# A change to a kernel

A Trainium2 kernel in raw Bass. Each change is traced through the code before it is run; then its result is given, and at the end why.

## The inputs

From the reference program:

~~~python
D_MODEL = 1024
BATCH = 1
SEQ = 256
DEPTH = 2
HEAD_DIM = 64
MOBA_HEADS = 8
MOBA_BLOCK = 256
MOBA_TOPK = 3
SB_HEADS = 8
MLA_HEADS = 8
MLA_Q_LORA = 256
MLA_KV_LORA = 128
MLA_NOPE = 64
MLA_ROPE = 32
MLA_V = 64
MLA_QK = MLA_NOPE + MLA_ROPE
ROPE_THETA = 500000.0
PARTIAL_ROT = HEAD_DIM // 4
Q_BLOCK = 128
D_FF = 2816
N_BRANCH = 3
BRANCH_W = 512
N_SUB = 3
EPS = 1e-6
MOBA_W = MOBA_HEADS * HEAD_DIM
SB_W = SB_HEADS * HEAD_DIM
SPLIT_1 = 3 * MOBA_W
SPLIT_2 = SPLIT_1 + 3 * SB_W
SPLIT_3 = SPLIT_2 + MLA_Q_LORA
SPLIT_4 = SPLIT_3 + MLA_KV_LORA
SPLIT_5 = SPLIT_4 + MLA_ROPE
N_IN = SPLIT_5 + N_BRANCH * D_MODEL
CHUNK = 64
N_MIXERS = 2
N_LAYERS_A = (DEPTH + 1) // 2
N_LAYERS_B = DEPTH // 2
A_HEADS = 8
A_HEAD_DIM = 64
A_V_DIM = 2 * A_HEAD_DIM
T5_BUCKETS = 32
T5_MAX_DIST = 1024
B_HEADS = 16
B_HEAD_DIM = D_MODEL // B_HEADS
LEFT_CHUNKS = 8
BAND = (LEFT_CHUNKS + 1) * CHUNK
MAX_REL = 256
N_EXPERTS = 16
N_GROUPS = 4
E_PER_GROUP = N_EXPERTS // N_GROUPS
TOPK_GROUPS = 1
def setup_inputs(seed=0):
    out = dict(first_inputs(seed))
    for name, value in second_inputs(seed + 1).items():
        if name != "x":
            out[name + "_2"] = value
    return out
def setup_inputs(seed=0):
    import zlib
    import numpy as np
    out = dict(_drawn_inputs(seed))
    spreads = {}
    factors = {'mla_q_norm': 3.23,
     'ada_b_2': 4.241,
     'norm_mix_g_2': 8.0,
     'norm_ffn_g_2': 3.979,
     't5_bias_2': 3.646,
     'a_q_gain_2': 8.0,
     'a_k_gain_2': 8.0,
     'a_lambda_2': 3.836,
     'a_subln_g_2': 8.0,
     'b_q_gain_2': 8.0,
     'b_k_gain_2': 8.0,
     'b_rel_bias_2': 8.0}
    for name, (base, spread) in spreads.items():
        noise = np.random.default_rng([zlib.crc32(name.encode()), seed]).standard_normal(out[name].shape)
        drawn = base * np.exp(spread * noise) if base else spread * noise
        out[name] = __import__('jax').numpy.asarray(drawn.astype(out[name].dtype))
    for name, factor in factors.items():
        out[name] = (out[name] * factor).astype(out[name].dtype)
    return out
~~~

## The kernel

This version passes the check below. Parts that the changes do not touch are left out, as marked.

~~~python
from contextlib import ExitStack
import math
import numpy as np
import concourse.bass as bass
from concourse import mybir
F32 = mybir.dt.float32
F32R = mybir.dt.float32r
ACT = mybir.ActivationFunctionType
ALU = mybir.AluOpType
AX = mybir.AxisListType.X
P = 128
S = 256
NT = S // P
D = 1024
KT = D // P
DEPTH = 2
FF = 2816
HD = 64
# ... lines 19 to 24 left out
EXP, EF = 16, 512
GROUPS = 4
BAND_CHUNK = 64
EPS = 1e-6
# ... lines 29 to 34 stand in the diff
UW = 768
UC = UW // P
UNITS = NVEC * D // UW
FIRST_UNITS = 3 * D // UW
SLICES = 4
# ... lines 40 to 42 left out
MOE_BLOCKS = EXP * EF // BLK
PROJ_W = 6 * 512 + QL + KVL + ROPE
Y_COL = (0, 1536, 512)
MQ, MK = 512, 2048
def mla_value_col(h):
# ... lines 48 to 54 stand in the diff
    _at += _w
N_CONST = _at
VEC = {}
_at = 0
for _name, _w in (("c", KT), ("c_2", KT), ("ada_b", NVEC * KT), ("pre", NSUB * KT), ("post", DEPTH * 3 * KT),
                  ("q_norm", DEPTH * 2), ("kv_norm", DEPTH), ("a_q", 1), ("a_k", 1), ("subln", 1), ("b_q", 1), ("b_k", 1)):
# ... lines 61 to 63 left out
def make_plan():
# ... lines 65 to 76 left out
        which = "ab"[l]
# ... lines 78 to 83 left out
    at = dict.fromkeys(kinds, 0)
    plan = []
    for step in steps:
# ... lines 87 to 97 left out
        }
        if kind == "ffn":
# ... lines 100 to 106 stand in the diff
                used.update(sq=2, hn=1)
        elif kind == "resid":
            used = dict(req=NT if step[1] < 6 else 0)
        elif kind == "soft":
            h = 16 if step[1] == "band" else 8
            used = dict(sc=h, mx=h, pr=h, u=h, ov=h)
        elif kind == "backT":
            used = dict(u=4, th=4, tf=4) if step[1] == "subln" else dict(u=4, th=4)
        else:
            used = uses[kind]
        for name, c in used.items():
# ... lines 118 to 153 stand in the diff
    return n0 + 6 * e + (6 if e < EXP - 1 else 4) + h
def ffn_order(start, units):
# ... lines 156 to 161 left out
def build(nc, wstream, ada_stream, xin, const_in, vec_in, bgate_in, lam_in, rbias_in, t5_in, t5hot_in, rel_in, rw_in, out):
# ... lines 163 to 168 left out
    with ExitStack() as ctx:
        def sb(name, shape, dt=F32):
            return ctx.enter_context(nc.sbuf_tensor(name, shape, dt))
        def sem(name):
            return ctx.enter_context(nc.semaphore(name))
        stage = sb("stage", [P, STAGES, CW])
        w_hi = sb("w_hi", [P, PARTS, CW], F32R)
# ... lines 176 to 194 stand in the diff
        tf_at = nc.sbuf_base
        tf = sb("tf", [P, 2, 512])
        prob = tok[:, :, 512:896]
        probT = pair[:].rearrange("p a t c -> p a (t c)")[:, :, 0:384]
# ... lines 199 to 209 stand in the diff
        vec = sb("vec", [P, N_VEC])
        mod = sb("mod", [P, NVEC, KT])
# ... lines 212 to 222 left out
        rw = sb("rw", [P, KT * EXP])
        rw_hi = sb("rw_hi", [P, KT * EXP], F32R)
# ... lines 225 to 231 stand in the diff
        rt = sb("rt", [P, 8, NT * EXP])
        t5 = sb("t5", [32, 8])
# ... lines 234 to 236 left out
        acc = ctx.enter_context(nc.psum_tensor("acc", [P, 4, 512], F32))
        gu = ctx.enter_context(nc.psum_tensor("gu", [P, 2, 512], F32))
        tr = ctx.enter_context(nc.psum_tensor("tr", [P, 2, 512], F32))
        h_banks = [acc[:, j, :] for j in range(4)] + [gu[:, j, :] for j in range(2)]
        landed = [sem(f"landed{i}") for i in range(STAGES)]
        chunk_ready = sem("chunk_ready")
        hi_ready = sem("hi_ready")
        pe_used = sem("pe_used")
        tr_full = sem("tr_full")
        tr_free = sem("tr_free")
        th_ready = sem("th_ready")
        tf_ready = sem("tf_ready")
        sg_ready = sem("sg_ready")
        hid_ready = sem("hid_ready")
# ... lines 251 to 285 left out
        h_full = sem("h_full")
        h_ready = sem("h_ready")
# ... lines 288 to 293 stand in the diff
        t5_sb = sem("t5_sb")
        t5_st = sem("t5_st")
# ... lines 296 to 300 left out
        def cst(name):
            return const[:, CONST[name][0]:CONST[name][1]]
        def col(name, i):
            return vec[:, VEC[name][0] + i:VEC[name][0] + i + 1]
        ident, flip, ones, tri = cst("ident"), cst("flip"), cst("ones"), cst("tri")
# ... lines 306 to 401 left out
        def _(act):
            ups = 0
            def hi(n, i=0, rounds=1):
                act.wait_ge(landed[n % STAGES], 16 * (n // STAGES + 1) + 16 * rounds * i)
                act.wait_ge(pe_used, n + 1 + STAGES * rounds * i)
                act.activation(w_hi[:, n % PARTS, :], stage[:, n % STAGES, :], ACT.Copy).then_inc(hi_ready, 1)
            def ahead(n):
                if n < n_chunks:
                    hi(n)
                    hi(n + 1)
# ... lines 412 to 447 left out
            def ffn(b, nb, units):
# ... lines 449 to 451 left out
                def silu(g, i=0):
                    act.wait_ge(pe_used, n_b(g) + 1 + PARTS + STAGES * i)
                    if not isinstance(i, int) or g >= 1:
                        act.wait_ge(hid_ready, g0 + g + 2 * i)
                    act.activation(pair[:, 0], gu[:, :, 0:BLK], ACT.Silu).then_inc(sg_ready, 1)
# ... lines 457 to 473 left out
                    block_(2 + peeled, i)
                silu(nb - 1)
# ... lines 476 to 533 stand in the diff
                def silu(g, i=0):
                    act.wait_ge(pe_used, moe_up_at(n0, g // 2, g % 2) + 2 + PARTS + 6 * i)
                    if not isinstance(i, int) or g:
                        act.wait_ge(hid_ready, g0 + g + 2 * i)
                    act.activation(pair[:, 0], gu[:, :, 0:BLK], ACT.Silu).then_inc(sg_ready, 1)
                def turn_hi(g, i=0):
                    act.wait_ge(tr_full, u0 + g + 1 + 2 * i)
                    dst = yT_hi[:, 2 * (g % 2):2 * (g % 2) + 2, :].rearrange("p a s -> p (a s)")
                    act.activation(dst, tr[:, (u0 + g) % 2, :], ACT.Copy).then_inc(th_ready, 1)
                def second(e, i=0):
                    hi(moe_up_at(n0, e, 1), i)
# ... lines 545 to 550 stand in the diff
                    hi(up0, i)
                    silu(1, i)
# ... lines 553 to 571 left out
            for step, b in plan:
# ... lines 573 to 580 left out
                    ffn(b, step[2], True)
                elif kind == "ffn":
# ... lines 583 to 594 stand in the diff
                        mean_square(b, t, acc[:, 2 * t:2 * t + 2, :].rearrange("p a c -> p (a c)"), NT + t)
                elif kind == "proj":
                    blocks = step[1]
                    def evac(j):
                        act.wait_ge(pe_used, b["n"] + 2 * j + 2 + PARTS)
                        w = 512 if j < 6 else PROJ_W - 6 * 512
                        act.activation(proj[:, :, 512 * j:512 * j + w], acc[:, 2 * (j % 2):2 * (j % 2) + 2, 0:w],
                                       ACT.Copy).then_inc(ev_ready, 1)
# ... lines 603 to 661 left out
                elif kind == "merge":
# ... lines 663 to 678 left out
                    for j in range(6):
# ... lines 680 to 685 left out
                        if j % 2 == 0:
                            for r in range(2):
                                u = b["u"] + j + r
                                act.wait_ge(tr_full, u + 1)
                                d = yT_hi[:, 2 * r:2 * r + 2, :].rearrange("p a s -> p (a s)")
                                act.activation(d, tr[:, u % 2, :], ACT.Copy).then_inc(th_ready, 1)
                    ahead(b["n"] + 18)
                    sigmoid(5)
                elif kind == "backT":
                    take_hi(b, 4, hT_hi, step[1] != "subln")
# ... lines 696 to 702 stand in the diff
                elif kind == "route":
                    act.wait_ge(tr_full, b["u"] + 1)
                    act.activation(tf[0:EXP, 0, 0:S], tr[0:EXP, b["u"] % 2, 0:S], ACT.Exp, scale=-1.0).then_inc(th_ready, 1)
                    for j in range(8):
                        act.wait_ge(h_full, 8 * step[1] + j + 1)
                        part, t, half = j // 4, j // 2 % 2, j % 2
                        act.activation((h_hi, h_lo)[part][:, t, half * 512:(half + 1) * 512], h_banks[j % 6],
                                       ACT.Copy).then_inc(h_ready, 1)
        @block.vector
        def _(dve):
# ... lines 713 to 719 left out
            def lo(n, i=0, rounds=1):
                dve.wait_ge(hi_ready, n + 1 + STAGES * rounds * i)
                dve.tensor_tensor(w_lo[:, n % PARTS, :], stage[:, n % STAGES, :], w_hi[:, n % PARTS, :].bitcast(F32),
                                  ALU.subtract).then_inc(chunk_ready, 1)
            def ahead(n):
                if n < n_chunks:
                    lo(n)
                    lo(n + 1)
            def flat(ap):
                return ap.rearrange("p a b -> p (a b)")
# ... lines 730 to 828 left out
            def ffn(b, k, nb):
# ... lines 830 to 833 left out
                def silu(g, i=0):
                    dve.wait_ge(sg_ready, g0 + g + 1 + 2 * i)
                    dve.tensor_tensor(hid, sg, gu[:, :, BLK:2 * BLK], ALU.mult).then_inc(hid_ready, 1)
# ... lines 837 to 874 left out
                lo(n0 + 3 * nb - 1)
                turn_lo(nb - 1)
# ... lines 877 to 958 stand in the diff
                def hidden(g, i=0):
                    dve.wait_ge(sg_ready, g0 + g + 1 + 2 * i)
                    for t in range(NT):
                        at = slice(g // 2, g // 2 + 1) if isinstance(i, int) else bass.ds(i + g // 2, 1)
                        ins = dve.scalar_tensor_tensor(pair[:, 1, t, :], pair[:, 0, t, :], gates[:, t, at],
                                                       gu[:, t, BLK:2 * BLK], ALU.mult, ALU.mult)
                    ins.then_inc(hid_ready, 1)
                def turn_lo(g, i=0):
                    dve.wait_ge(th_ready, th0 + g + 1 + 2 * i)
                    at = slice(2 * (g % 2), 2 * (g % 2) + 2)
                    dve.tensor_tensor(flat(yT_lo[:, at, :]), tr[:, (u0 + g) % 2, :], flat(yT_hi[:, at, :]).bitcast(F32),
                                      ALU.subtract).then_inc(tr_free, 1)
                def second(e, i=0):
                    lo(moe_up_at(n0, e, 1), i)
                    hidden(2 * e, i)
# ... lines 974 to 979 stand in the diff
                    lo(up0, i)
                    hidden(1, i)
# ... lines 982 to 1015 left out
            for step, b in plan:
# ... lines 1017 to 1030 left out
                    ffn(b, step[1], step[2])
                elif kind == "ffn":
# ... lines 1033 to 1045 stand in the diff
                    for t in range(NT):
                        a = flat(acc[:, 2 * t:2 * t + 2, :])
# ... lines 1048 to 1173 left out
                        dve.scalar_tensor_tensor(prob[:, s, :], gu[:, s, 0:384], HD ** -0.5, cst("strict"),
                                                 ALU.mult, ALU.add).then_inc(s_free, 1)
# ... lines 1176 to 1241 left out
                elif kind == "backT":
                    if step[1] == "subln":
                        take_lo(b, 4, hT_hi, hT_lo, lambda c: (col("subln", 0), 0.8, ALU.mult))
                    else:
                        take_lo(b, 4, hT_hi, hT_lo)
                elif kind == "out":
# ... lines 1248 to 1254 stand in the diff
                        v = proj[:, t, 0:2048].rearrange("p (h e) -> p h e", e=HD)
                        f = rs[:, 32 * t:32 * t + 32].unsqueeze(2).to_broadcast([P, 32, HD])
# ... lines 1257 to 1325 left out
        def _(pe):
            def mm3(dst, l_hi, l_lo, r_hi, r_lo, start, stop, signal=None):
                ins = pe.matmul(dst, l_hi, r_hi, start=start, stop=False, skip_group_check=True)
                if signal is not None:
                    ins.then_inc(signal, 1)
                pe.matmul(dst, l_hi, r_lo, start=False, stop=False, skip_group_check=True)
                return pe.matmul(dst, l_lo, r_hi, start=False, stop=stop, skip_group_check=True)
            def chunk_wait(n, i=0, rounds=1):
                pe.wait_ge(chunk_ready, n + 1 + STAGES * rounds * i)
# ... lines 1335 to 1365 left out
            def gate_row(b, u):
                for r in range(2):
                    pe.wait_ge(tf_ready, b["tf"] + r + 1)
                    pe.wait_ge(tr_free, u + r + 1)
                    pe.matmul(tr[:, (u + r) % 2, :], ones, tf[:, (b["tf"] + r) % 2, :], start=True,
                              stop=True).then_inc(tr_full, 1)
            def ffn(b, nb, k=None):
# ... lines 1373 to 1375 left out
                def up(n, half, g, i=0):
                    if half == 0:
                        pe.wait_ge(hid_ready, g0 + g + 2 * i)
                    columns(n, lambda t: gu[:, t, :], 4 * half, 4, half == 0, half == 1, i=i)
                def turn_hidden(g, i=0):
                    hid = pair[:, 1]
                    pe.wait_ge(hid_ready, g0 + g + 1 + 2 * i)
                    turn(u_of(g), [hid[:, t, c * P:(c + 1) * P] for c in range(2) for t in range(NT)], i, per_turn)
                def down(n, g, first=False, last=False, i=0):
                    pe.wait_ge(tr_free, u_of(g) + 1 + 2 + per_turn * i)
                    rows(n, lambda k, t: tuple(v[:, (2 * k + t) * P:(2 * k + t + 1) * P] for v in (hid_hi, hid_lo)),
                         first, last, i)
# ... lines 1388 to 1411 left out
                turn_hidden(nb - 1)
                if k is not None:
# ... lines 1414 to 1538 stand in the diff
                    g = 2 * e + j
                    if not isinstance(i, int) or g:
                        pe.wait_ge(hid_ready, g0 + g + 2 * i)
# ... lines 1542 to 1544 left out
                def turn_hidden(g, i=0):
                    pe.wait_ge(hid_ready, g0 + g + 1 + 2 * i)
                    turn(u0 + g, [pair[:, 1, t, c * P:(c + 1) * P] for c in range(2) for t in range(NT)], i, 2)
                def down(e, h, i=0):
# ... lines 1549 to 1580 left out
            def small_mm(dst, lhs, rhs, start=True, stop=True):
                return pe.matmul(dst, lhs, rhs, start=start, stop=stop, skip_group_check=True)
# ... lines 1583 to 1601 left out
            for step, b in plan:
                kind = step[0]
                if kind == "norm":
                    pe.wait_ge(src_ready, b["src"] + 1)
# ... lines 1606 to 1609 left out
                    ffn(b, step[2], step[1])
                elif kind == "ffn":
# ... lines 1612 to 1618 stand in the diff
                        pe.wait_ge(tr_full, b["u"] + 2 + MOE_BLOCKS)
                        pe.nop().then_inc(tr_full, MOE_TURNS - MOE_BLOCKS - 2)
# ... lines 1621 to 1823 left out
def constants():
    c = np.zeros((P, N_CONST), np.float32)
    def put(name, v):
        c[:, CONST[name][0]:CONST[name][1]] = np.asarray(v, np.float32).reshape(P, -1)
# ... lines 1828 to 1830 left out
    put("ones", np.ones((P, P)))
# ... lines 1832 to 1837 stand in the diff
    put("strict", np.where(np.concatenate([keep, np.ones((P, P), bool), keep], 1), 0.0, -BIG))
# ... lines 1839 to 1845 left out
    put("rank", np.tile(np.arange(EXP, 0, -1), (P, NT)))
    put("grank", np.tile(np.arange(GROUPS, 0, -1), (P, NT)))
# ... lines 1848 to 1855 left out
    at = 0
# ... lines 1857 to 1860 left out
        kt, width = block.shape[1], block.shape[2]
# ... lines 1862 to 1877 left out
    def col_blocks(m, width=512):
        for half in range(2):
# ... lines 1880 to 1896 left out
    for l, which in enumerate("ab"):
# ... lines 1898 to 1919 left out
    def put(name, *parts):
        cols = np.concatenate([np.asarray(p).reshape(-1, P).T for p in parts], 1)
        v[:, VEC[name][0]:VEC[name][1]] = cols
# ... lines 1923 to 1930 left out
    for name, src in (("a_q", "a_q_gain_2"), ("a_k", "a_k_gain_2"), ("b_q", "b_q_gain_2"), ("b_k", "b_k_gain_2")):
# ... lines 1932 to 1953 left out
~~~

## The check

Each version is built for the chip and then run in the instruction-level simulator with its race detector on. The run must end, and the outputs must be finite and agree with the reference within bounds. A version can fail by a data race, a semaphore race, a deadlock, NaN or inf, wrong values, a read of memory that it has not written, or a refusal by the build. The simulator fills memory that was never written with NaN and refuses most reads of bytes that still belong to an earlier tile.

## Change 1, to the kernel above

~~~diff
--- before.py
+++ after.py
@@ -29,6 +29,7 @@
 BIG = 1e30
 BLK = 256
 CW = 2048
+SLOTS = 64
 STAGES = 6
 PARTS = 3
 NVEC = DEPTH * 9 + DEPTH * 6
@@ -48,7 +49,7 @@
     return (MQ if h < 4 else MK) + NH * QK_C + (h % 4) * HD
 CONST = {}
 _at = 0
-for _name, _w in (("ident", P), ("flip", P), ("ones", P), ("tri", P), ("before", P), ("slots", P), ("causal", 384), ("strict", 384), ("chunked", 384),
+for _name, _w in (("ident", P), ("flip", P), ("ones", P), ("tri", P), ("before", P), ("slots", P), ("twin", SLOTS), ("causal", 384), ("strict", 384), ("chunked", 384),
                   ("cos_p", NT * 8), ("sin_p", NT * 8), ("cos_m", NT * 16), ("sin_m", NT * 16),
                   ("rank", NT * EXP), ("grank", NT * GROUPS)):
     CONST[_name] = (_at, _at + _w)
@@ -100,7 +101,7 @@
             nb = step[2]
             used = dict(n=3 * nb, u=nb + 2 + (0 if step[3] else FFN_UNITS), th=nb, tf=2, hid=nb)
             if step[3]:
-                used.update(u=MOE_TURNS, th=MOE_HIGHS)
+                used.update(u=MOE_TURNS)
         elif kind == "proj":
             used = dict(n=2 * step[1], ev=step[1])
             if step[1] == 6:
@@ -118,36 +119,33 @@
             at[name] += c
     plan.append((("end",), dict(at)))
     return plan
-PAIRS = EXP // 2
-PAIRS = EXP // 2
+QUADS = EXP // 4
 def moe_events():
-    tr_at, high_at = {}, {}
-    def event(*what, high=True):
+    tr_at = {}
+    def event(*what):
         tr_at[what] = len(tr_at)
-        if high:
-            high_at[what] = len(high_at)
-    def tail(p):
-        event("pick", p, high=False)
-        event("weight", p, high=False)
-    for r in range(KT):
+    for r in range(4):
         event("g", 0, r)
-    tail(0)
     for e in range(EXP + 1):
-        rounds = [("g", e // 2 + 1, 4 * (e % 2) + r) for r in range(4)] if e < EXP - 2 else []
         if e:
-            event("hid", e - 1)
+            event("turn", e - 1)
             event("y", e - 1, 0)
             event("y", e - 1, 1)
-        for r in rounds:
-            event(*r)
-        if rounds and e % 2:
-            tail(e // 2 + 1)
-    return tr_at, high_at
-MOE_TR, MOE_HIGH = moe_events()
+        for what in moe_extra(e):
+            event(*what)
+    return tr_at
+def moe_extra(e):
+    if e == EXP:
+        return []
+    q, i = e // 4, e % 4
+    extra = [("pick", 0, 0), ("pick", 0, 1), ("weight", 0)] if e == 0 else []
+    if q + 1 < QUADS:
+        extra.append(("g", q + 1, i))
+        if i:
+            extra.append(("weight", q + 1) if i == 3 else ("pick", q + 1, i - 1))
+    return extra
+MOE_TR = moe_events()
 MOE_TURNS = 2 + len(MOE_TR)
-MOE_HIGHS = len(MOE_HIGH)
-PAIR_TR = MOE_TR["hid", 2] - MOE_TR["hid", 0]
-PAIR_HIGH = MOE_HIGH["hid", 2] - MOE_HIGH["hid", 0]
 def moe_up_at(n0, e, j):
     return n0 + 2 * j if e == 0 else n0 + 6 * e - 2 + 4 * j
 def moe_down_at(n0, e, h):
@@ -176,19 +174,26 @@
         w_lo = sb("w_lo", [P, PARTS, CW], F32R)
         x = sb("x_tok", [P, NT, D])
         tok = sb("tok", [P, NT, D])
+        hT_at = nc.sbuf_base
         hT_hi = sb("hT_hi", [P, KT, S], F32R)
         hT_lo = sb("hT_lo", [P, KT, S], F32R)
+        pickT = nc.alloc_sbuf_tensor_at("pickT", [P, 2, 4, 2 * P], F32R, offset=hT_at)
+        y_parts = [[nc.alloc_sbuf_tensor_at(f"y{part}{h}", [P, 512], F32R, offset=hT_at + KT * S * 4 + (2 * h + i) * 2048)
+                    for i, part in enumerate(("hi", "lo"))] for h in range(2)]
         proj_at = nc.sbuf_base
         proj = sb("proj", [P, NT, PROJ_W])
         h_hi = nc.alloc_sbuf_tensor_at("h_hi", [P, NT, D], F32R, offset=proj_at)
         h_lo = nc.alloc_sbuf_tensor_at("h_lo", [P, NT, D], F32R, offset=proj_at + NT * D * 4)
-        pick = nc.alloc_sbuf_tensor_at("pick", [P, NT, 2 * P], F32R, offset=proj_at + 2 * NT * D * 4)
-        g_lo = nc.alloc_sbuf_tensor_at("g_lo", [P, KT, S], F32R, offset=proj_at + 2 * NT * (D + P) * 4)
+        pick = nc.alloc_sbuf_tensor_at("pick", [P, NT, 4, 2, SLOTS], F32R, offset=proj_at + 2 * NT * D * 4)
+        yT_at = nc.sbuf_base
         yT_hi = sb("yT_hi", [P, 4, S], F32R)
         yT_lo = sb("yT_lo", [P, 4, S], F32R)
+        sgT = nc.alloc_sbuf_tensor_at("sgT", [P, 4 * SLOTS], F32, offset=yT_at)
+        hidT = nc.alloc_sbuf_tensor_at("hidT", [P, 4 * SLOTS], F32, offset=yT_at + 4 * SLOTS * 4)
         qk_at = nc.sbuf_base
         qk = sb("qk", [P, 16, S])
-        g_hi = nc.alloc_sbuf_tensor_at("g_hi", [P, KT, S], F32R, offset=qk_at)
+        got = [nc.alloc_sbuf_tensor_at(f"got{j}", [P, KT, 4 * SLOTS], F32, offset=qk_at + j * KT * 4 * SLOTS * 4)
+               for j in range(2)]
         pair = sb("pair", [P, 2, NT, BLK])
         hid_hi = yT_hi[:, 0:2, :].rearrange("p a s -> p (a s)")
         hid_lo = yT_lo[:, 0:2, :].rearrange("p a s -> p (a s)")
@@ -199,11 +204,7 @@
         mixp = tf[:, 0, 0:384]
         bias_in = proj[:, :, 3072:3456]
         rope_t = pair[:, 0].rearrange("p t c -> p (t c)").rearrange("p (i w) -> p i w", i=4)
-        pickT = nc.alloc_sbuf_tensor_at("pickT", [P, 2, 4 * P], F32R, offset=qk_at + KT * S * 4)
-        pickg = qk[:, 12:14, :]
-        y1 = nc.alloc_sbuf_tensor_at("y1", [P, 2, 512], F32R, offset=tf_at)
-        y_parts = (tuple(v[:, 2:4, :].rearrange("p a s -> p (a s)") for v in (yT_hi, yT_lo)), (y1[:, 0, :], y1[:, 1, :]))
-        gathered = ((hT_hi, hT_lo), (g_hi, g_lo))
+        both = pair[:].rearrange("p a t c -> p a (t c)")
         ada_stage = proj[:].rearrange("p t c -> p (t c)")[:, 0:SLICES * 2 * UW].rearrange("p (q c) -> p q c", q=SLICES)
         ada_acc = qk[:, 0:6, :].rearrange("p a s -> p (a s)").rearrange("p (b c) -> p b c", b=2)
         const = sb("const", [P, N_CONST])
@@ -225,7 +226,7 @@
         rw_lo = sb("rw_lo", [P, KT * EXP], F32R)
         rbias = sb("rbias", [P, EXP])
         gates = sb("gates", [P, NT, EXP])
-        slot_w = sb("slot_w", [P, 2, 2])
+        slot_w = sb("slot_w", [P, 2, 4])
         rank = sb("rank", [P, NT, EXP])
         fullest = sb("fullest", [P, 1])
         fullest_i = sb("fullest_i", [P, 1], mybir.dt.int32)
@@ -288,6 +289,7 @@
         sent_ready = sem("sent_ready")
         count_ready = sem("count_ready")
         pick_ready = sem("pick_ready")
+        both_ready = sem("both_ready")
         rwhi_ready = sem("rwhi_ready")
         rw_ready = sem("rw_ready")
         t5_mm = sem("t5_mm")
@@ -476,58 +478,32 @@
                 hi(n0 + 3 * nb - 1)
                 turn_hi(nb - 1, u_of(nb - 1))
                 ahead(n0 + 3 * nb)
-            def moe(b):
-                n0, g0 = b["n"], b["hid"]
-                u0 = b["u"] + 2
-                def silu(e, j, i=0):
-                    g = 2 * e + j
-                    act.wait_ge(pe_used, moe_up_at(n0, e, j) + 2 + PARTS + 24 * i)
-                    if not isinstance(i, int) or g >= 2:
-                        act.wait_ge(hid_ready, g0 + g - 1 + 8 * i)
-                    act.activation(pair[:, 0, j, :], gu[:, j, 0:BLK], ACT.Silu).then_inc(sg_ready, 1)
-                def high(what, dst, width=512, i=0):
-                    u = u0 + MOE_TR[what]
-                    act.wait_ge(tr_full, u + 1 + 2 * PAIR_TR * i)
-                    act.activation(dst, tr[:, u % 2, 0:width], ACT.Copy).then_inc(th_ready, 1)
-                def gather_hi(p, r, i=0):
-                    high(("g", p, r), gathered[p % 2][0][:, r, :], S, i)
-                def expert(e, i=0):
-                    rounds = [(e // 2 + 1, 4 * (e % 2) + r) for r in range(4)] if e < EXP - 2 else []
-                    up1, next0 = moe_up_at(n0, e, 1), moe_up_at(n0, e + 1, 0)
+            def moe(b, l):
+                n0, u0 = b["n"], b["u"] + 2
+                def copy_both(e, j):
+                    act.wait_ge(chunk_ready, moe_up_at(n0, e, j) + 2)
+                    act.activation(both[:, j, :], gu[:, j, :], ACT.Copy).then_inc(both_ready, 1)
+                def silu(e):
+                    u = u0 + MOE_TR["turn", e]
+                    act.wait_ge(tr_full, u + 1)
+                    act.activation(sgT[:], tr[:, u % 2, 0:4 * SLOTS], ACT.Silu).then_inc(sg_ready, 2)
+                def y_high(e, h):
+                    u, q = u0 + MOE_TR["y", e, h], e // 4
+                    if e % 4 == 0 and h == 0:
+                        act.wait_ge(tr_free, u0 + MOE_TR["weight", q] + 1 + 2)
+                    act.wait_ge(tr_full, u + 1)
+                    act.activation(y_parts[h][0][:], tr[:, u % 2, :], ACT.Copy,
+                                   scale=slot_w[:, q % 2, e % 4:e % 4 + 1]).then_inc(th_ready, 1)
+                for e in range(EXP + 1):
                     if e:
-                        silu(e - 1, 1, i)
-                        hi(moe_down_at(n0, e - 1, 0), i, 4)
-                        high(("hid", e - 1), hid_hi, i=i)
-                        hi(moe_down_at(n0, e - 1, 1), i, 4)
-                    hi(up1, i, 4)
-                    silu(e, 0, i)
+                        copy_both(e - 1, 1)
+                        silu(e - 1)
+                    if e < EXP:
+                        copy_both(e, 0)
                     if e:
-                        high(("y", e - 1, 0), y_parts[0][0], i=i)
-                    hi(up1 + 1, i, 4)
-                    if e:
-                        high(("y", e - 1, 1), y_parts[1][0], i=i)
-                    if e < EXP - 1:
-                        hi(next0, i, 4)
-                    for r in rounds[:2]:
-                        gather_hi(*r, i)
-                    if e < EXP - 1:
-                        hi(next0 + 1, i, 4)
-                    for r in rounds[2:]:
-                        gather_hi(*r, i)
-                for r in range(KT):
-                    gather_hi(0, r)
-                expert(0)
-                expert(1)
-                with act.Fori(0, (PAIRS - 2) // 2) as i:
-                    for e in range(2, 6):
-                        expert(e, i)
-                expert(EXP - 2)
-                expert(EXP - 1)
-                silu(EXP - 1, 1)
-                high(("hid", EXP - 1), hid_hi)
-                for h in range(2):
-                    hi(moe_down_at(n0, EXP - 1, h))
-                    high(("y", EXP - 1, h), y_parts[h][0])
+                        y_high(e - 1, 0)
+                        y_high(e - 1, 1)
+                act.nop().then_inc(hi_ready, 3 * MOE_BLOCKS)
                 ahead(n0 + 3 * MOE_BLOCKS)
             def moe_dense(b):
                 n0, g0, u0 = b["n"], b["hid"], b["u"] + 2
@@ -545,6 +521,8 @@
                     silu(2 * e, i)
                     turn_hi(2 * e, i)
                     hi(moe_up_at(n0, e, 1) + 1, i)
+                hi(n0)
+                hi(n0 + 1)
                 second(0)
                 with act.Fori(0, EXP - 1) as i:
                     up0 = moe_up_at(n0, 1, 0)
@@ -583,12 +561,11 @@
                     l = (step[1] - 3 * DEPTH) // 2
                     act.wait_ge(count_ready, l + 1)
                     most = act.value_load(fullest_i[0:1, 0:1], min_val=0, max_val=S)
-                    with act.If(most <= P):
-                        moe(b)
+                    with act.If(most <= SLOTS):
+                        moe(b, l)
                     with act.Else():
                         moe_dense(b)
-                        act.wait_ge(th_ready, b["th"] + MOE_BLOCKS)
-                        act.nop().then_inc(th_ready, MOE_HIGHS - MOE_BLOCKS)
+                        act.nop().then_inc(both_ready, 2 * EXP)
                 elif kind == "resid" and step[1] < 6:
                     for t in range(NT):
                         act.wait_ge(pe_used, b["n"] + PARTS) if t else act.wait_ge(half_done, step[1] + 1)
@@ -696,7 +673,8 @@
                 elif kind == "out":
                     for c in range(2, 4):
                         hi(b["n"] + c)
-                    ahead(b["n"] + 4)
+                    if step[1] < 3 * DEPTH:
+                        ahead(b["n"] + 4)
                 elif kind == "out_norm":
                     act.wait_ge(o_free, b["ov"])
                     act.activation(tok[:], proj[:, :, 0:D], ACT.Square, scale=128 ** -0.5).then_inc(sq_ready, 1)
@@ -877,82 +855,51 @@
                 take_unit(nb - 1)
                 ahead(n0 + 3 * nb)
             def moe(b, k, l):
-                n0, g0, th0 = b["n"], b["hid"], b["th"]
+                n0, th0 = b["n"], b["th"]
                 u0 = b["u"] + 2
-                def select(p, i=0):
-                    for e in range(2):
-                        at = slice(2 * p + e, 2 * p + e + 1) if isinstance(i, int) else bass.ds(4 * i + 2 * p + e, 1)
+                def select(q):
+                    places = cst("slots")[:, 0:SLOTS].unsqueeze(1).to_broadcast([P, 2, SLOTS])
+                    for j in range(4):
                         for t in range(NT):
-                            dst = slice(e * P, (e + 1) * P)
-                            dve.tensor_scalar(pick[:, t, dst], cst("slots"), rank[:, t, at], None, ALU.is_equal)
-                            ins = dve.tensor_scalar(pickg[:, t, dst], cst("slots"), rank[:, t, at], gates[:, t, at],
-                                                    ALU.is_equal, ALU.mult)
+                            ins = dve.tensor_scalar(pick[:, t, j, :, :], places, rank[:, t, 4 * q + j:4 * q + j + 1], None,
+                                                    ALU.is_equal)
                     ins.then_inc(pick_ready, 1)
-                def gather_lo(p, r, i=0):
-                    u = u0 + MOE_TR["g", p, r]
-                    dve.wait_ge(th_ready, th0 + MOE_HIGH["g", p, r] + 1 + 2 * PAIR_HIGH * i)
-                    dve.tensor_copy(gathered[p % 2][1][:, r, :], tr[:, u % 2, S:2 * S]).then_inc(tr_free, 1)
-                def gather_end(p, i=0):
-                    for what, dst in (("pick", pickT[:, p % 2, :]), ("weight", slot_w[:, p % 2, :])):
-                        u = u0 + MOE_TR[what, p]
-                        dve.wait_ge(tr_full, u + 1 + 2 * PAIR_TR * i)
-                        dve.tensor_copy(dst, tr[:, u % 2, 0:dst.shape[-1]]).then_inc(tr_free, 1)
-                def hidden(e, j, i=0):
-                    dve.wait_ge(sg_ready, g0 + 2 * e + j + 1 + 8 * i)
-                    if j == 0:
-                        dve.wait_ge(tr_free, u0 + MOE_TR["weight", e // 2] + 1 + 2 + 2 * PAIR_TR * i)
-                    dve.scalar_tensor_tensor(pair[:, 1, j, :], pair[:, 0, j, :], slot_w[:, e // 2 % 2, e % 2:e % 2 + 1],
-                                             gu[:, j, BLK:2 * BLK], ALU.mult, ALU.mult).then_inc(hid_ready, 1)
-                def low(what, hi_, dst, i=0):
+                def take(what, dst):
                     u = u0 + MOE_TR[what]
-                    dve.wait_ge(th_ready, th0 + MOE_HIGH[what] + 1 + 2 * PAIR_HIGH * i)
-                    dve.tensor_tensor(dst, tr[:, u % 2, :], hi_.bitcast(F32), ALU.subtract).then_inc(tr_free, 1)
-                def expert(e, i=0):
-                    rounds = [(e // 2 + 1, 4 * (e % 2) + r) for r in range(4)] if e < EXP - 2 else []
-                    up1, next0 = moe_up_at(n0, e, 1), moe_up_at(n0, e + 1, 0)
+                    dve.wait_ge(tr_full, u + 1)
+                    dve.tensor_copy(dst, tr[:, u % 2, 0:dst.shape[-1]]).then_inc(tr_free, 1)
+                def gathered(q, i):
+                    take(("g", q, i), flat(got[q % 2][:, 2 * i:2 * i + 2, :]))
+                def extra(e):
+                    for what in moe_extra(e):
+                        if what[0] == "g":
+                            if what[2] == 0:
+                                select(what[1])
+                            gathered(*what[1:])
+                        elif what[0] == "pick":
+                            _, q, x = what
+                            take(what, flat(pickT[:, q % 2, 2 * x:2 * x + 2, :]))
+                        else:
+                            take(what, slot_w[:, what[1] % 2, :])
+                def hidden(e):
+                    u = u0 + MOE_TR["turn", e]
+                    dve.wait_ge(sg_ready, b["hid"] + 2 * (e + 1))
+                    dve.tensor_tensor(hidT[:], sgT[:], tr[:, u % 2, 4 * SLOTS:8 * SLOTS], ALU.mult).then_inc(tr_free, 1)
+                def y_low(e, h):
+                    u, q = u0 + MOE_TR["y", e, h], e // 4
+                    dve.wait_ge(th_ready, th0 + 2 * e + h + 1)
+                    dve.scalar_tensor_tensor(y_parts[h][1][:], tr[:, u % 2, :], slot_w[:, q % 2, e % 4:e % 4 + 1],
+                                             y_parts[h][0][:].bitcast(F32), ALU.mult, ALU.subtract).then_inc(tr_free, 1)
+                gate_row(b, k, b["u"], lambda: select(0))
+                for i in range(4):
+                    gathered(0, i)
+                for e in range(EXP + 1):
                     if e:
-                        hidden(e - 1, 1, i)
-                    if rounds and e % 2 == 0:
-                        select(e // 2 + 1, i)
-                    if e:
-                        lo(moe_down_at(n0, e - 1, 0), i, 4)
-                        low(("hid", e - 1), hid_hi, hid_lo, i)
-                        lo(moe_down_at(n0, e - 1, 1), i, 4)
-                    lo(up1, i, 4)
-                    if e:
-                        low(("y", e - 1, 0), *y_parts[0], i)
-                    hidden(e, 0, i)
-                    if e:
-                        low(("y", e - 1, 1), *y_parts[1], i)
-                    lo(up1 + 1, i, 4)
-                    for r in rounds[:2]:
-                        gather_lo(*r, i)
-                    if e < EXP - 1:
-                        lo(next0, i, 4)
-                    for r in rounds[2:3]:
-                        gather_lo(*r, i)
-                    if e < EXP - 1:
-                        lo(next0 + 1, i, 4)
-                    for r in rounds[3:]:
-                        gather_lo(*r, i)
-                    if rounds and e % 2:
-                        gather_end(e // 2 + 1, i)
-                gate_row(b, k, b["u"], lambda: select(0))
-                for r in range(KT):
-                    gather_lo(0, r)
-                gather_end(0)
-                expert(0)
-                expert(1)
-                with dve.Fori(0, (PAIRS - 2) // 2) as i:
-                    for e in range(2, 6):
-                        expert(e, i)
-                expert(EXP - 2)
-                expert(EXP - 1)
-                hidden(EXP - 1, 1)
-                low(("hid", EXP - 1), hid_hi, hid_lo)
-                for h in range(2):
-                    lo(moe_down_at(n0, EXP - 1, h))
-                    low(("y", EXP - 1, h), *y_parts[h])
+                        hidden(e - 1)
+                        y_low(e - 1, 0)
+                        y_low(e - 1, 1)
+                    extra(e)
+                dve.nop().then_inc(hid_ready, MOE_BLOCKS)
                 ahead(n0 + 3 * MOE_BLOCKS)
             def moe_dense(b, k):
                 n0, g0, th0, u0 = b["n"], b["hid"], b["th"], b["u"] + 2
@@ -974,6 +921,8 @@
                     turn_lo(2 * e, i)
                     lo(moe_up_at(n0, e, 1) + 1, i)
                 gate_row(b, k, b["u"])
+                lo(n0)
+                lo(n0 + 1)
                 second(0)
                 with dve.Fori(0, EXP - 1) as i:
                     up0 = moe_up_at(n0, 1, 0)
@@ -1033,13 +982,13 @@
                     l = (step[1] - 3 * DEPTH) // 2
                     dve.wait_ge(count_ready, l + 1)
                     most = dve.value_load(fullest_i[0:1, 0:1], min_val=0, max_val=S)
-                    with dve.If(most <= P):
+                    with dve.If(most <= SLOTS):
                         moe(b, step[1], l)
                     with dve.Else():
                         moe_dense(b, step[1])
                         dve.wait_ge(tr_free, b["u"] + 2 + 2 + MOE_BLOCKS)
                         dve.nop().then_inc(tr_free, MOE_TURNS - MOE_BLOCKS - 2)
-                        dve.nop().then_inc(pick_ready, PAIRS)
+                        dve.nop().then_inc(pick_ready, QUADS)
                 elif kind == "resid":
                     k = step[1]
                     dve.wait_ge(tr_free, b["u"] + 2)
@@ -1248,7 +1197,8 @@
                     gate_row(b, step[1], b["u"])
                     lo(b["n"] + 2)
                     lo(b["n"] + 3)
-                    ahead(b["n"] + 4)
+                    if step[1] < 3 * DEPTH:
+                        ahead(b["n"] + 4)
                 elif kind == "head_norm":
                     dve.wait_ge(rs_done, b["req"] + 1)
                     for t in range(NT):
@@ -1414,125 +1364,111 @@
                     sum_unit(nb - 1)
                 down(n0 + 3 * nb - 1, nb - 1, False, True)
             def moe(b, l):
-                n0, g0 = b["n"], b["hid"]
+                n0 = b["n"]
                 u0 = b["u"] + 2
-                def bank(what, i=0):
+                def bank(what):
                     u = u0 + MOE_TR[what]
-                    pe.wait_ge(tr_free, u + 1 + 2 * PAIR_TR * i)
+                    pe.wait_ge(tr_free, u + 1)
                     return tr[:, u % 2, :]
-                def taken(what, i=0):
-                    pe.wait_ge(tr_free, u0 + MOE_TR[what] + 1 + 2 + 2 * PAIR_TR * i)
-                def gather(p, r, i=0):
-                    if r == 0:
-                        pe.wait_ge(pick_ready, l * PAIRS + p + 1 + 2 * i)
-                    dst = bank(("g", p, r), i)
-                    for part, h in enumerate((h_hi, h_lo)):
-                        for t in range(NT):
-                            ins = pe.matmul(dst[:, part * S:(part + 1) * S], h[:, t, r * P:(r + 1) * P],
-                                            pick[:, t, :], start=(t == 0), stop=(t == NT - 1), skip_group_check=True)
+                def taken(what):
+                    pe.wait_ge(tr_free, u0 + MOE_TR[what] + 1 + 2)
+                def gather(q, i):
+                    if i == 0:
+                        pe.wait_ge(pick_ready, l * QUADS + q + 1)
+                    dst = bank(("g", q, i)).rearrange("p (r e s) -> p r e s", r=2, e=4)
+                    for r in range(2):
+                        c = slice((2 * i + r) * P, (2 * i + r + 1) * P)
+                        for j, (h, t) in enumerate((h, t) for h in (h_hi, h_lo) for t in range(NT)):
+                            ins = small_mm(dst[:, r], h[:, t, c], pick[:, t, :, 0, :], j == 0, j == 3)
                     ins.then_inc(tr_full, 1)
-                def gather_end(p, i=0):
-                    dst = bank(("pick", p), i)
-                    for j in range(4):
-                        e, t = j // 2, j % 2
-                        ins = pe.transpose(dst[:, j * P:(j + 1) * P], pick[:, t, e * P:(e + 1) * P].bitcast(F32), ident)
+                def extra(e):
+                    for what in moe_extra(e):
+                        if what[0] == "g":
+                            gather(*what[1:])
+                        elif what[0] == "pick":
+                            dst = bank(what)
+                            for j in range(4):
+                                src = pick[:, j % 2, 2 * what[2] + j // 2].rearrange("p a s -> p (a s)").bitcast(F32)
+                                ins = pe.transpose(dst[:, j * P:(j + 1) * P], src, ident)
+                            ins.then_inc(tr_full, 1)
+                        else:
+                            dst = bank(what)
+                            for j in range(4):
+                                for t in range(NT):
+                                    src = pick[:, t, j].rearrange("p a s -> p (a s)").bitcast(F32)
+                                    e_ = 4 * what[1] + j
+                                    ins = small_mm(dst[:, j:j + 1], src, gates[:, t, e_:e_ + 1], t == 0, t == NT - 1)
+                            ins.then_inc(tr_full, 1)
+                def sides(dst, src, first, last, n):
+                    for k in range(4):
+                        rows_ = slice(SLOTS * (k % 2), SLOTS * (k % 2) + SLOTS)
+                        ins = small_mm(dst[rows_, :], src(k), stage[:, n % STAGES, k * 512:(k + 1) * 512],
+                                       first and k < 2, last and k >= 2)
+                        yield ins
+                def landed_at(n):
+                    pe.wait_ge(landed[n % STAGES], 16 * (n // STAGES + 1))
+                def up(e, j, half):
+                    q, n = e // 4, moe_up_at(n0, e, j) + half
+                    if half == 0:
+                        if e % 4 == 0 and j == 0:
+                            taken(("g", q, 3))
+                        if e:
+                            pe.wait_ge(both_ready, 2 * EXP * l + 2 * (e - 1) + j + 1)
+                    landed_at(n)
+                    at = slice(SLOTS * (e % 4), SLOTS * (e % 4) + SLOTS)
+                    *_, ins = sides(gu[:, j, :], lambda k: got[q % 2][:, 4 * half + k, at], half == 0, half == 1, n)
+                    ins.then_inc(chunk_ready, 1)
+                def turn_hidden(e):
+                    pe.wait_ge(both_ready, 2 * EXP * l + 2 * e + 2)
+                    dst = bank(("turn", e))
+                    for c in range(8):
+                        at = (c // 4) * BLK + (c % 2) * P
+                        ins = small_mm(dst[:, c * SLOTS:(c + 1) * SLOTS], both[:, c // 2 % 2, at:at + P], cst("twin"))
                     ins.then_inc(tr_full, 1)
-                    dst = bank(("weight", p), i)
-                    for e in range(2):
-                        for t in range(NT):
-                            ins = pe.matmul(dst[:, e:e + 1], pickg[:, t, e * P:(e + 1) * P], ones[:, 0:1],
-                                            start=(t == 0), stop=(t == NT - 1), skip_group_check=True)
+                def down(e, h):
+                    if h == 0:
+                        taken(("turn", e))
+                    n = moe_down_at(n0, e, h)
+                    dst = bank(("y", e, h))
+                    landed_at(n)
+                    for k, ins in enumerate(sides(dst, lambda k: hidT[:, k * SLOTS:(k + 1) * SLOTS], True, True, n)):
+                        if h and k == 0:
+                            ins.then_inc(chunk_ready, 1)
                     ins.then_inc(tr_full, 1)
-                def up(e, j, half, i=0):
-                    p, n = e // 2, moe_up_at(n0, e, j) + half
-                    if half == 0:
-                        if e % 2 == 0 and j == 0:
-                            taken(("g", p, KT - 1), i)
-                        if not isinstance(i, int) or e:
-                            pe.wait_ge(hid_ready, g0 + 2 * e + j - 1 + 8 * i)
-                    chunk_wait(n, i, 4)
-                    slots = slice((e % 2) * P, (e % 2 + 1) * P)
-                    src_hi, src_lo = gathered[p % 2]
-                    for k in range(4):
-                        c = slice(k * 512, (k + 1) * 512)
-                        ins = mm3(gu[:, j, :], src_hi[:, 4 * half + k, slots], src_lo[:, 4 * half + k, slots],
-                                  w_hi[:, n % PARTS, c], w_lo[:, n % PARTS, c], half == 0 and k == 0, half == 1 and k == 3)
-                    ins.then_inc(pe_used, 1)
-                def turn_hidden(e, i=0):
-                    pe.wait_ge(hid_ready, g0 + 2 * e + 2 + 8 * i)
-                    dst = bank(("hid", e), i)
-                    for k in range(4):
-                        ins = pe.transpose(dst[:, k * P:(k + 1) * P], pair[:, 1, k // 2, (k % 2) * P:(k % 2 + 1) * P], ident)
-                    ins.then_inc(tr_full, 1)
-                def down(e, h, i=0):
-                    if h == 0:
-                        taken(("hid", e), i)
-                    n = moe_down_at(n0, e, h)
-                    dst = bank(("y", e, h), i)
-                    chunk_wait(n, i, 4)
-                    for k in range(4):
-                        c = slice(k * 512, (k + 1) * 512)
-                        ins = mm3(dst, hid_hi[:, k * P:(k + 1) * P], hid_lo[:, k * P:(k + 1) * P],
-                                  w_hi[:, n % PARTS, c], w_lo[:, n % PARTS, c], k == 0, k == 3,
-                                  signal=pe_used if h and k == 0 else None)
-                    ins.then_inc(tr_full, 1)
-                def scatter(e, h, i=0):
-                    taken(("y", e, h), i)
-                    if e % 2 == 0 and h == 0:
-                        taken(("pick", e // 2), i)
-                    first, last = isinstance(i, int) and e == 0, isinstance(i, int) and e == EXP - 1
+                def scatter(e, h):
+                    taken(("y", e, h))
                     for t in range(NT):
-                        lhs = pickT[:, e // 2 % 2, (2 * (e % 2) + t) * P:(2 * (e % 2) + t + 1) * P]
-                        ins = pe.matmul(acc[:, 2 * t + h, :], lhs, y_parts[h][0], start=first, stop=False,
-                                        skip_group_check=True)
+                        lhs = pickT[:, e // 4 % 2, e % 4, t * P:(t + 1) * P]
+                        ins = small_mm(acc[:, 2 * t + h, :], lhs, y_parts[h][0][:], e == 0, False)
                         if h == 0 and t == 0:
-                            ins.then_inc(pe_used, 1)
-                        ins = pe.matmul(acc[:, 2 * t + h, :], lhs, y_parts[h][1], start=False, stop=last,
-                                        skip_group_check=True)
-                        if last and h == 1 and t == 0:
+                            ins.then_inc(chunk_ready, 1)
+                        ins = small_mm(acc[:, 2 * t + h, :], lhs, y_parts[h][1][:], False, e == EXP - 1)
+                        if e == EXP - 1 and h == 1 and t == 0:
                             ins.then_inc(half_done, 1)
-                    if last and h == 1:
+                    if e == EXP - 1 and h == 1:
                         ins.then_inc(whole_done, 1)
-                def expert(e, i=0):
-                    rounds = [(e // 2 + 1, 4 * (e % 2) + r) for r in range(4)] if e < EXP - 2 else []
-                    up(e, 0, 0, i)
+                pe.nop().then_inc(pe_used, 3 * MOE_BLOCKS)
+                gate_row(b, b["u"])
+                for i in range(4):
+                    gather(0, i)
+                for e in range(EXP + 1):
+                    if e < EXP:
+                        up(e, 0, 0)
                     if e:
-                        turn_hidden(e - 1, i)
-                    up(e, 0, 1, i)
+                        turn_hidden(e - 1)
+                    if e < EXP:
+                        up(e, 0, 1)
                     if e:
-                        down(e - 1, 0, i)
-                        down(e - 1, 1, i)
-                        scatter(e - 1, 0, i)
-                    for r in rounds[:1]:
-                        gather(*r, i)
+                        down(e - 1, 0)
+                        down(e - 1, 1)
+                    if e < EXP:
+                        up(e, 1, 0)
                     if e:
-                        scatter(e - 1, 1, i)
-                    for r in rounds[1:2]:
-                        gather(*r, i)
-                    up(e, 1, 0, i)
-                    for r in rounds[2:3]:
-                        gather(*r, i)
-                    up(e, 1, 1, i)
-                    for r in rounds[3:]:
-                        gather(*r, i)
-                    if rounds and e % 2:
-                        gather_end(e // 2 + 1, i)
-                gate_row(b, b["u"])
-                for r in range(KT):
-                    gather(0, r)
-                gather_end(0)
-                expert(0)
-                expert(1)
-                with pe.Fori(0, (PAIRS - 2) // 2) as i:
-                    for e in range(2, 6):
-                        expert(e, i)
-                expert(EXP - 2)
-                expert(EXP - 1)
-                turn_hidden(EXP - 1)
-                down(EXP - 1, 0)
-                down(EXP - 1, 1)
-                scatter(EXP - 1, 0)
-                scatter(EXP - 1, 1)
+                        scatter(e - 1, 0)
+                        scatter(e - 1, 1)
+                    extra(e)
+                    if e < EXP:
+                        up(e, 1, 1)
             def moe_dense(b):
                 n0, g0, u0 = b["n"], b["hid"], b["u"] + 2
                 def up(e, j, i=0):
@@ -1612,7 +1548,7 @@
                     l = (step[1] - 3 * DEPTH) // 2
                     pe.wait_ge(count_ready, l + 1)
                     most = pe.value_load(fullest_i[0:1, 0:1], min_val=0, max_val=S)
-                    with pe.If(most <= P):
+                    with pe.If(most <= SLOTS):
                         moe(b, l)
                     with pe.Else():
                         moe_dense(b)
@@ -1832,6 +1768,7 @@
     put("tri", (r[:, None] >= r[None, :]))
     put("before", (r[:, None] < r[None, :]))
     put("slots", np.tile(r, (P, 1)))
+    put("twin", np.concatenate([np.eye(SLOTS), np.eye(SLOTS)], 0))
     keep = r[None, :] <= r[:, None]
     put("causal", np.where(np.concatenate([keep, np.ones((P, P), bool), keep], 1), 0.0, -BIG))
     keep = r[:, None] < r[None, :]
~~~

### Trace

1. Hunks in order.
- Constants: `SLOTS = 64` and a `twin` constant (64 columns) are added.
- Plan: `th` becomes `nb` = 32 and `u` stays MOE_TURNS. `moe_events` is rebuilt over 4 quads.
- SBUF: `pickT` and `y_parts` go over hT, `pick` over proj, `sgT`/`hidT` over yT, `got` over qk, `both` over pair. `slot_w` becomes [P,2,4].
- Semaphores: `both_ready` is new.
- ACT, DVE and PE `moe` are rewritten without loops. Weights are read in fp32 straight from `stage`, and PE increments `chunk_ready`.
- `moe_dense` issues its first two `hi`/`lo` itself, and `out` skips `ahead` when `step[1] >= 6`. The branch limit becomes SLOTS, with nop top-ups.

2. Do the overlays fit? `pickT` is 2·4·256·4 = 8192 B, exactly hT_hi. The four y tiles take 4·2048 = 8192 B, exactly hT_lo. The two `got` buffers take 16384 B, equal to qk. `pick` ends at 16384+4096 = 20480 B, below proj's 27904 B. `sgT` and `hidT` are 1024 B each inside yT_hi. Real growth is 272 B per partition.

3. Do event counts agree? There are 4 first gathers, 48 turn/y events, 3 extras at e=0 for quad 0, 12 further gathers and 9 pick/weight events: 76, so MOE_TURNS = 78. DVE frees each event once, in PE's order: turn, y, y, extra(e). ACT gives `th_ready` 2·16 = 32, `sg_ready` 2·16 = 32, and DVE's nop gives `hid_ready` 32. `pick_ready` gets 4, matched by QUADS in the dense branch. `both_ready` gets 32, matched by `2 * EXP`.

4. Is the arithmetic right? `sides` puts k=0,2 in rows 0–63 and k=1,3 in rows 64–127. `first and k < 2` starts each half once. The Trainium skill's PSUM page says a start clears one bank only on the quadrants written, so k=1 leaves rows 0–63 alone. `twin` adds both halves in `turn_hidden`: c=0..3 gives gate tiles (j0,0),(j0,128),(j1,0),(j1,128), and c=4..7 the same from column 256. That is the order `hidT` needs. y's two halves are added by the doubled slots in `pick`. The low part is `tr * w - y_hi`, matching ACT's `scale=slot_w`.

5. Gather layout: `dst[:, r]` is [P,4,64] and rhs `pick[:, t, :, 0, :]` is [P,4,64]. Starting r=1 clears r=0's bits, but r=0's four matmuls are over. `flat(got[...2i:2i+2])` takes the same 512 columns. The transposes write expert-major then t, as `pickT[..., e % 4, t*P:...]` reads. Values close.

6. Can buffers be overwritten early?
- `select(1)` at e=0 follows `take(weight 0)`, whose `tr_full` proves PE finished with quad 0's `pick`. At e=4 it follows weight 1 from e=3.
- `got[0]` is rewritten from g(2,0) at e=4, after PE's up(3,1,1).
- `copy_both(1,0)` follows `silu(0)`, which waited for turn 0.
- `sgT`: turn(e)'s bank needs event turn(e)−2 freed, which lies after turn(e−1).
- `y_high(e,h)` waits for down(e,h), issued by PE after scatter(e−1,h).
- `slot_w[0]` is rewritten at e=7, after y_low(3,1).

7. Bank conflicts: up(1,0,0) waits `both_ready` 1, and up(1,1,0) waits 2. On tr, silu finishes before DVE reads the bank through `sg_ready`, and y_high before y_low through `th_ready`. Consecutive y events use opposite banks. No pair meets.

8. Stage counts, with the base at n0 because `out` no longer runs ahead. Expert 0's ups give n0+1..n0+4. At e=1, ups give +5 and +6, down(0,1)'s first matmul gives +7 (chunk 6 read), up(1,1,0) gives +8 (chunk 7 read), scatter(0,0) gives +9 (chunk 8 read), and up(1,1,1) gives +10. `copy_both(1,1)` waits n0+8+2 = n0+10. A middle trip, e=8: ups at 46,47 and 50,51, downs of 7 at 48,49; it repeats the pattern. At e=16, down(15,1) gives +95 and scatter(15,0) gives +96. The total is right and no trip starves.

9. Is the hand-back of `chunk_ready` from PE to DVE ordered at that last trip? Scatter waits `taken(("y", 15, 0))`, then increments. DVE runs y_low(15,1), a nop, then `ahead(n0 + 96)`, whose `lo` waits only `hi_ready` n0+97. ACT reaches that `hi` after y_high(15,1), which needs down(15,1) and not scatter. Its other waits are `landed`, and `pe_used` n0+97, already satisfied by PE's opening nop of 96. No printed edge puts scatter(15,0) before `lo(n0 + 96)`.

10. So `chunk_ready` at n0+95 can reach n0+96 by scatter or by DVE's `lo`. A stage refill that waits for n0+96, for chunk n0+101 over chunk n0+95, can be met by either. The bytes are safe, since down(15,1) was finished before y_high(15,1), but the count is ambiguous. The loader is left out; `lo` is stage's last reader in the old code, so `chunk_ready` is its natural wait. After the first MoE further chunks do follow.

11. The nops: `pe_used` jumps after `count_ready`, behind finished work. `hi_ready` jumps once, after ACT's last y wait. `hid_ready` likewise. The skill warns that a nop does not prove completion, but the reused bytes have `tr_full` or `th_ready` edges besides.

12. Operand legality: fp32 matmuls pair F32 with F32 and gathers pair F32R with F32R. Outputs at partition 64 with 64 columns fit the column-tile rule. The scalar engine takes a [P,1] scale pointer. Every new SBUF name is written before its read.

13. Weighing: data, space and trip counts close. The one unclosed place is the unordered pair of increments on `chunk_ready` at the sparse path's end, whose certainty depends on the unseen loader wait and on the maximum count being at most 64. The forecast leans to a semaphore race, with a pass close behind. For a pass, the riskiest access is PE's direct read of `stage`, closed by `landed_at(n)` and the shifted `chunk_ready` increments.

Verdict before the run: it fails with a semaphore race (chance of passing: 46 in 100).

### Result

The version failed with a semaphore race.

~~~text
SemaphoreRace: DVE (I-6640) increments semaphore 106:chunk_ready from 320 to 321 and is not ordered after SP (I-17540)'s wait for it >= 320, which can be met by PE (I-14388) (incremented it to 320) and also by this update: on hardware the wait may pass after either.
~~~

## Trying a fix

Steps 9 and 10 found this: the first MoE has `n0` = 224, so PE's `scatter(15, 0)` makes 320 and DVE's `lo(n0 + 96)` makes 321. DVE must be ordered behind PE's last increment before its `ahead`.

~~~diff
--- before.py
+++ after.py
@@ -901,4 +901,5 @@
                     extra(e)
                 dve.nop().then_inc(hid_ready, MOE_BLOCKS)
+                dve.wait_ge(chunk_ready, n0 + 3 * MOE_BLOCKS)
                 ahead(n0 + 3 * MOE_BLOCKS)
             def moe_dense(b, k):
~~~

DVE's later increments now follow all 96 from PE, including the one SP's wait for 320 counts. No cycle arises: `scatter(15, 0)` needs only `y_low(15, 0)`, which DVE has already run. PE's first increment follows its wait for the chunks of `out`, so the opposite handover is ordered. The dense branch leaves `chunk_ready` to DVE alone. The remaining risk is a hidden race or a value bound in unchecked later steps. Chance of passing: 80 in 100.

The patched version passed the check.

The run confirms that the added wait orders the hand-back; the patched version was not run on a chip. The patch cures the fault and gives up only overlap between `scatter(15, 0)` and DVE's `ahead`. "needs only `y_low(15, 0)`" is true of DVE's work alone: `down(15, 1)`, queued before the scatter, also waits on `landed_at(n)`. PE's wait in `out` rests on left-out lines.

## Why change 1 failed

The rule, for a wait for at least a count: an increment that the wait did not count is safe if it is ordered after the wait or after the increments that the wait counted. It races only when it is ordered after neither, and DVE's step to 321 had neither order. Before the change DVE's `lo` made the increments, in one engine's order.

On a chip the bytes look safe (not run): either order follows the reads in `down(15, 1)`, and a missing scatter increment only makes the count lower. The loader's lines are left out.

The trace in hindsight. The forecast before the first run was right, and steps 9 and 10 decided it. Recounted: 4 + 6·15 = 94 after e = 15, then 95 and 96; 76 events plus 2 give 78; 256 + 16 = 272 bytes. Step 10 rested on a loader that is left out; the message confirms SP's wait, and PE's increment to its value fits the sparse branch being taken. The trace named no second fault, and the patched version, which differs only by the added wait, supports its closures of the data hazards in the simulator.

To carry over. When a semaphore's increments move from one engine to another for one stretch of a kernel, check at the hand-back that the returning engine's first increment is ordered after the other's last, or else after every wait that it could help to meet. A wait on a different semaphore, here `hi_ready`, may depend only on earlier work of the other engine.
